# A change to a kernel

A Trainium2 kernel in Tile. Each change is traced through the code before it is run; then its result is given, and at the end why.

## The inputs

From the reference program:

~~~python
D_MODEL = 2048
BATCH = 1
SEQ = 512
DEPTH = 1
DEC_BATCH = 1
DEC_SEQ = 64
PAST_LEN = 128
CHUNK = 64
N_META = 16
Q_BLOCK = 128
EPS = 1e-6
N_DIFF_HEADS = 8
DIFF_HEAD_DIM = 64
DIFF_V_DIM = 2 * DIFF_HEAD_DIM
D_DIFF_QK = N_DIFF_HEADS * 2 * DIFF_HEAD_DIM
D_DIFF = N_DIFF_HEADS * DIFF_V_DIM
DIFF_SCALE = DIFF_HEAD_DIM ** -0.5
N_MLA_HEADS = 8
MLA_NOPE_DIM = 128
MLA_ROPE_DIM = 64
MLA_V_DIM = 128
MLA_Q_LORA = 512
MLA_KV_LORA = 256
D_MLA = N_MLA_HEADS * MLA_V_DIM
MLA_SCALE = (MLA_NOPE_DIM + MLA_ROPE_DIM) ** -0.5
ROPE_THETA = 10000.0
D_MIX = D_DIFF + D_MLA
D_IN = 2 * D_DIFF_QK + D_DIFF + MLA_Q_LORA + MLA_KV_LORA + MLA_ROPE_DIM
OFF_K = D_DIFF_QK
OFF_V = 2 * D_DIFF_QK
OFF_CQ = OFF_V + D_DIFF
OFF_CKV = OFF_CQ + MLA_Q_LORA
OFF_KR = OFF_CKV + MLA_KV_LORA
REL_BUCKETS = 32
REL_MAX_DIST = 128
D_FF = ((8 * D_MODEL // 3 + 255) // 256) * 256
kernel_name = 'hymba_diff_mla_streaming_encoder_step'
~~~

The reference program's inputs, by name, type and shape:

~~~text
x_prompt: float32 [1, 512, 2048]
x_sample: float32 [1, 64, 2048]
cache_diff_k: float32 [1, 1, 128, 8, 2, 64]
cache_diff_v: float32 [1, 1, 128, 8, 128]
cache_mla_ckv: float32 [1, 1, 128, 256]
cache_mla_krope: float32 [1, 1, 128, 64]
meta_tokens: float32 [16, 2048]
rel_bias: float32 [32, 8]
norm_attn_g: float32 [1, 2048]
w_in: float32 [1, 2048, 3904]
diff_lambda: float32 [1, 4, 64]
diff_subln_g: float32 [1, 128]
mla_q_norm_g: float32 [1, 512]
mla_w_uq: float32 [1, 512, 1536]
mla_kv_norm_g: float32 [1, 256]
mla_w_ukv: float32 [1, 256, 2048]
w_out: float32 [1, 2048, 2048]
norm_ffn_g: float32 [1, 2048]
ffn_w_gate: float32 [1, 2048, 5632]
ffn_w_up: float32 [1, 2048, 5632]
ffn_w_down: float32 [1, 5632, 2048]
final_norm_g: float32 [2048]
~~~

## The kernel

This version passes the check below. Parts that the changes do not touch are left out, as marked.

~~~python
import itertools
import math
from contextlib import ExitStack
import numpy as np
import concourse.bass as bass
import concourse.tile as tile
from concourse import mybir
from concourse._compat import with_exitstack
F32 = mybir.dt.float32
F32R = mybir.dt.float32r
AF = mybir.ActivationFunctionType
ALU = mybir.AluOpType
# ... lines 13 to 15 left out
P = 128
D = 2048
KC = D // P
SEQ, NM, NS, PAST = 512, 16, 64, 128
# ... lines 20 to 22 left out
TH = T // 2
TP = T + PAST
QH = TQ // 2
TPH = TP // 2
H = 8
DH = 64
# ... lines 29 to 35 left out
NREL = 656
OFF_K, OFF_V, OFF_CQ, OFF_CKV, OFF_KR = 1024, 2048, 3072, 3584, 3840
WR_BUFS, WH_BUFS, Z_BUFS, OT_BUFS = 2, 2, 3, 4
HELD = 2
class Streams:
    def __init__(self):
        self.now = 0.0
        self.live = []
        self.slots = {}
    def bank(self, name, bufs):
        self.slots[name] = [0.0] * bufs
    def take(self, name):
        free = self.slots[name]
        while not free or free[0] > self.now:
            yield max(free[0] - self.now, 0.01) if free else 0.1
        free.pop(0)
    def give(self, name, delay):
        self.slots[name].append(self.now + delay)
        self.slots[name].sort()
    def spawn(self, rank, gen, after=()):
        e = dict(rank=rank, gen=gen, ready=self.now, after=list(after), done=False)
        self.live.append(e)
# ... lines 58 to 76 left out
class OrderedTensorEngine:
    def __init__(self, tc, streams):
        self.tc, self.streams, self.pe = tc, streams, tc.nc.tensor
    def matmul(self, out, lhsT, rhs, start, stop):
        n = int(np.prod(rhs.shape[1:]))
        self.streams.now += max(n, 256) * (0.00042 if rhs.dtype == F32R else 0.00168)
        self.tc.keep_in_program_order(self.pe.matmul(out, lhsT, rhs, start=start, stop=stop))
# ... lines 84 to 96 left out
def encoder_step(
    ctx: ExitStack,
    tc: tile.TileContext,
    x_prompt, x_sample, cache_k, cache_v, cache_ckv, cache_kr, meta, rel_bias,
    g_attn, w_in, lam_p, g_sub, g_q, w_uq, g_kv, w_ukv, w_out, g_ffn, w_gate, w_up, w_down, g_fin,
    c_onehot, c_cos, c_sin, c_rot, c_ident, c_kmask, c_qmask,
    y_prompt, y_sample, nk_p, nv_p, nckv_p, nkr_p, nk_s, nv_s, nckv_s, nkr_s,
):
    nc = tc.nc
    V, S, Q, G = Engine(tc, nc.vector), Engine(tc, nc.scalar), Engine(tc, nc.sync), nc.gpsimd
    st = Streams()
    PE = OrderedTensorEngine(tc, st)
    cp = ctx.enter_context(tc.tile_pool(name="cp", bufs=1))
# ... lines 110 to 125 stand in the diff
        V.tensor_tensor(lo, src, f32(hi), op=ALU.subtract)
    def split(hi, lo, src):
        S.activation(hi, src, AF.Copy)
        sub_lo(lo, src, hi)
    def split_scaled(hi, lo, src, g):
        S.activation(hi, src, AF.Copy, scale=g)
        V.scalar_tensor_tensor(lo, src, g, f32(hi), op0=ALU.mult, op1=ALU.subtract)
    def rsqrt(r, v):
        S.activation(r, v, AF.Ln)
        S.activation(r, r, AF.Exp, scale=-0.5)
        V.tensor_tensor(v, v, r, op=ALU.mult)
        V.scalar_tensor_tensor(v, v, -0.5, r, op0=ALU.mult, op1=ALU.mult)
        V.scalar_tensor_tensor(r, v, 1.5, r, op0=ALU.add, op1=ALU.mult)
    def weights(src, kcs, cols, pool=None):
        pool = pool or wp
        wr = pool.tile([P, kcs, cols], F32, name="wr", tag="wr", bufs=WR_BUFS)
        load(wr, src)
        wh = pool.tile([P, kcs, cols], F32R, name="wh", tag="wh", bufs=WH_BUFS)
        wl = pool.tile([P, kcs, cols], F32R, name="wl", tag="wl", bufs=WH_BUFS)
        split(wh, wl, wr)
        return wh, wl
    def mm3(outs, wh, wl, xh, xl, start, stop):
        n = len(outs)
        for p, (w, x) in enumerate(((wh, xh), (wh, xl), (wl, xh))):
            for i in range(n):
                PE.matmul(outs[i], w, x[i], start=start and p == 0, stop=stop and p == 2)
    def halves(ap):
        n = ap.shape[1] // 2
        return [ap[:, 0:n], ap[:, n:2 * n]]
    def project(ps, wsrc, xs):
        n = xs[0][0].shape[1] // 2
        for hf in range(2):
            wh, wl = weights(
                wsrc[hf * 8 * P:(hf + 1) * 8 * P, :].rearrange("(k p) c -> p k c", p=P), 8, P)
            for k in range(8):
                kc = hf * 8 + k
                mm3([ps[:, 0, 0:n], ps[:, 1, 0:n]], wh[:, k, :], wl[:, k, :],
                    halves(xs[kc][0]), halves(xs[kc][1]), kc == 0, kc == KC - 1)
                yield 0
    def project_stacked(ps, wsrc, xs):
        n = xs[0][0].shape[1] // 2
        for hf in range(2):
            wr = wp.tile([P, 8, P], F32, name="wr", tag="wr", bufs=WR_BUFS)[:, :, 0:DH]
            load(wr, wsrc[hf * 8 * P:(hf + 1) * 8 * P, :].rearrange("(k p) c -> p k c", p=P))
            w = wp.tile([P, 8, P], F32R, name="wh", tag="wh", bufs=WH_BUFS)
            split(w[:, :, 0:DH], w[:, :, DH:P], wr)
            for k in range(8):
                kc = hf * 8 + k
                for j, x in enumerate(xs[kc]):
                    for i, xi in enumerate(halves(x)):
                        PE.matmul(ps[:, i, 0:n], w[:, k, :], xi, start=kc + j == 0, stop=kc + j == KC)
                yield 0
    def probabilities_times_values(pt_b, p5, vkeys, vpast, pool, tbanks, pso, pace, done):
        def evac(name, src, rows, cols):
            hi = pool.tile([P, cols], F32R, name=name + "h", tag="pkh", bufs=3)
            lo = pool.tile([P, cols], F32R, name=name + "l", tag="pkl", bufs=3)
            split(hi[0:rows], lo[0:rows], src[0:rows, 0:cols])
            return hi, lo
        def times_values(n, p, c0):
            rows = p[0].shape[0]
            vh, vl = (v[0:rows] for v in vkeys[n])
            ph, pl = p
            for m, (a, b) in enumerate(((vh, ph), (vh, pl), (vl, ph))):
                PE.matmul(po[:, c0:c0 + ph.shape[1]], a, b, start=(n == 0 and m == 0), stop=(n == 3 and m == 2))
        def cut(pair, rows, c0, c1):
            return tuple(t[0:rows, c0:c1] for t in pair)
        yield from st.take("po")
        po = pso.tile([P, 512], F32, name="po", tag="po")
        last = []
        for g, blocks in enumerate((((0, 0), (0, 1), (0, 2), (0, 3)), ((1, 0), (1, 1), (1, 2), (1, 3)),
# ... lines 196 to 198 left out
            bank, tbank = tbanks[g % len(tbanks)]
            yield from st.take(bank)
            tp = tbank()
            for n, (t, b) in enumerate(blocks):
                PE.transpose(tp[:, n * P:(n + 1) * P], pt_b[b][:, t * P:(t + 1) * P], ident)
            w = len(blocks) * P
            if g == 3:
                PE.transpose(tp[:, w:w + NS], p5[:, OWN:OWN + P], ident[0:NS, 0:NS])
                PE.transpose(tp[0:OWN, w + NS:w + 2 * NS], p5[:, 0:OWN], ident[0:NS, 0:NS])
                w += NS
            pair = evac(f"pk{g}", tp, P, w)
            if g == 3:
                own = [pool.tile([P, NS], F32R, name="p5" + x) for x in "hl"]
                split(own[0][0:OWN], own[1][0:OWN], tp[0:OWN, w:w + NS])
# ... lines 213 to 220 left out
            st.give(bank, 1.9)
# ... lines 222 to 224 left out
        done(po, 0, SEQ)
        st.give("po", 1.2)
        yield pace
        yield from st.take("po")
        po5 = pso.tile([P, 512], F32, name="po", tag="po")
        n = 0
        for (vh, vl), (ph, pl) in ((vpast, cut(pair, P, 256, 256 + NS)),
                                   ([v[0:OWN] for v in vkeys[4]], cut(own, OWN, 0, NS))):
            for a, b in ((vh, ph), (vh, pl), (vl, ph)):
                PE.matmul(po5[:, 0:NS], a, b, start=(n == 0), stop=(n == 5))
                n += 1
        done(po5[:, 0:NS], SEQ, TQ)
        st.give("po", 1.0)
    def scores(b, sp, passes):
# ... lines 239 to 244 left out
        for bank, w, k0 in pieces:
            for i, (q, k) in enumerate(passes):
                PE.matmul(sp[0:n, bank, 0:w], q[:, q0:q0 + n], k[:, k0:k0 + w],
                          start=i == 0, stop=i == len(passes) - 1)
        if flat:
            return n, W, sp[0:n, 0, 0:W], lambda t: t
        return n, W, sp[0:n, :, 0:W // 2], lambda t: t.rearrange("p (a b) -> p a b", a=2)
    def ev(ps, n=TH):
# ... lines 253 to 256 left out
    def sum_squares(bank, tiles, tile_of):
        n = tiles[0].shape[1]
        total = None
        for z in tiles:
# ... lines 261 to 263 left out
            if total is None:
# ... lines 265 to 268 left out
        yield from st.take(bank)
        pq = PSUMS[bank]()
        for i in range(2):
            PE.matmul(pq[:, i, 0:n // 2], ones, total[:, i * (n // 2):(i + 1) * (n // 2)], start=True, stop=True)
        return pq
    xspill = dp.tile([KC, P, TQ], F32, name="xspill")
    x1spill = dp.tile([KC, P, TQ], F32, name="x1spill")
    x2spill = dp.tile([KC, P, TQ], F32, name="x2spill")
# ... lines 277 to 279 left out
    mspill = [dp.tile([P, TQ], F32, name=f"mspill{h}") for h in range(KC)]
    kmask = dp.tile([P, TP], F32, name="kmask")
    qmask = dp.tile([P, TQ], F32, name="qmask")
    trow = dp.tile([H, NREL], F32, name="trow")
    tsk = dp.tile([H, P, NREL], F32, name="tsk")
    def skewed(h, first, rows, cols):
        return bass.AP(tsk.tensor, tsk.offset + h * P * NREL + first, [[NREL - 1, rows], [1, cols]])
    with ExitStack() as ph:
        xp = ph.enter_context(tc.tile_pool(name="xp", bufs=1))
        az = ph.enter_context(tc.tile_pool(name="az", bufs=1))
        pj = ph.enter_context(tc.tile_pool(name="pj", bufs=2, space=PSUM))
        pss = ph.enter_context(tc.tile_pool(name="pss", bufs=1, space=PSUM))
        pst = ph.enter_context(tc.tile_pool(name="pst", bufs=1, space=PSUM))
        pso = ph.enter_context(tc.tile_pool(name="pso", bufs=1, space=PSUM))
        def pjt():
            return pj.tile([P, 2, 512], F32, name="ps", tag="ps")
        def sbig(name="sp"):
            return pss.tile([P, 2, 512], F32, name=name, tag="sp")
        PSUMS.update(ps=pjt, sp=sbig)
        def tbank(name="tp"):
            return pst.tile([P, 512], F32, name=name, tag="tp")
# ... lines 301 to 304 left out
        LATE = ((9, "h"), (13, "h"), (13, "l"), (15, "h"), (15, "l"), (12, "h"), (12, "l"), (14, "h"), (14, "l"),
                (11, "l"), (9, "l"), (11, "h"), (10, "h"), (10, "l"), (8, "h"), (8, "l"))
        x = {}
        for k, w in [(k, "h") for k in range(7)] + list(LATE) + [(k, "l") for k in range(7)] + [(7, "h"), (7, "l")]:
            x[k, w] = x_room(k, w, f"x{w}{k}")
        xh, xl = [[x[k, w] for k in range(KC)] for w in "hl"]
        xs1 = list(zip(xh, xl))
        xsq = [(a[:, NM:T], b[:, NM:T]) for a, b in xs1]
        rb = az.tile([P, T], F32, name="rb", tag="rb")
        lamv = az.tile([P, 2], F32, name="lamv")
# ... lines 315 to 321 stand in the diff
        with tc.tile_pool(name="xn", bufs=1) as xn, tc.tile_pool(name="xc", bufs=1, side="right") as xc:
            gains = xn.tile([P, P], F32, name="gains")
            V.memset(gains, 0.0)
# ... lines 325 to 344 stand in the diff
                    elif j == 4:
                        load(t[0:NM, :], x_prompt[SEQ - NM:SEQ, cs])
# ... lines 347 to 353 stand in the diff
                    both = sbig("pxt").rearrange("p a b -> p (a b)")
                    parts = [(both[:, 0:T], slice(0, T))]
                    outs = [both[:, o:o + n] for o, n in tok]
                else:
                    main, rest = tbank("pxa"), pso.tile([P, 512], F32, name="pxb", tag="po")
                    parts = [(main, slice(0, SEQ)), (rest[:, 0:OWN], slice(SEQ, T))]
                    outs = [main[:, o:o + n] for o, n in tok[:4]] + [rest[:, 0:OWN]]
                for j, (o, n) in enumerate(tok):
                    PE.transpose(outs[j], xt_in[cg, j][0:n, k * P:(k + 1) * P], ident[0:n, 0:n])
                xt = xn.tile([P, T], F32, name="xt", tag="xt", bufs=7)
                g = gA[:, kc:kc + 1]
                for src, c in parts:
                    split_scaled(xh[kc][:, c], xl[kc][:, c], src, g)
                    V.tensor_copy(xt[:, c], src)
                store(xspill[kc], xt[:, NM:T])
            def squares(cg, js):
                for j in js:
                    n = tok[j][1]
                    S.activation(junk[0:n], xt_in[cg, j][0:n], AF.Square, accum_out=ssp[0:n, j, cg:cg + 1])
            def raw_weights(pool, r0, c0):
                wr = pool.tile([P, 8, P], F32, name="wr", tag="wr", bufs=WR_BUFS)
                load(wr, w_in[r0:r0 + 8 * P, c0:c0 + P].rearrange("(k p) c -> p k c", p=P))
                return wr
            def split_raw(pool, wr):
                wh = pool.tile([P, 8, P], F32R, name="wh", tag="wh", bufs=WH_BUFS)
# ... lines 379 to 386 stand in the diff
            load_x(3)
            lamt = xc.tile([P, 4, DH], F32, name="lamt")
            load(lamt, lam_p.rearrange("a b -> (a b)").unsqueeze(0).to_broadcast([P, 4 * DH]).rearrange(
                "p (a b) -> p a b", a=4))
            pg = tbank("pg")
            PE.transpose(pg[:, 0:P], gains, ident)
            gT = cp.tile([P, rows], F32, name="gT")
# ... lines 394 to 413 stand in the diff
                    ws.append(split_raw((wp, xn)[kc // 2 - 2], raws[kc // 2]))
                elif kc == 8:
                    store(trow, trs)
                elif kc == 10:
                    ws.append(split_raw(wp, raws[4]))
                for i, ps in enumerate((psq, psk)):
                    wh, wl = ws[kc // 8 * 2 + i]
                    c0, n = ((NM, QH), (0, TH))[i]
                    mm3([ps[:, 0, 0:n], ps[:, 1, 0:n]], wh[:, kc % 8, :], wl[:, kc % 8, :],
                        halves(xh[kc][:, c0:T]), halves(xl[kc][:, c0:T]), kc == 0, kc == KC - 1)
            psv = sbig("psv")
            def first_values(hf):
                wh, wl = ws[4 + hf]
                for k in range(8):
                    kc = 8 * hf + k
                    mm3([psv[:, 0, 0:TH], psv[:, 1, 0:TH]], wh[:, k, :], wl[:, k, :],
                        halves(xh[kc]), halves(xl[kc]), kc == 0, kc == KC - 1)
# ... lines 431 to 436 left out
            ws.append(split_raw(wp, raws[5]))
            pb = [tbank("prb"), pso.tile([P, 512], F32, name="prb", tag="po")]
            for j, (o, n) in enumerate(tok):
                PE.matmul(pb[j // 4][:, o % SEQ:o % SEQ + n], rc[0:n, j:j + 1].to_broadcast([n, P]),
                          ident[0:n, 0:n], start=True, stop=True)
            for p, c in zip(pb, (slice(0, SEQ), slice(SEQ, T))):
# ... lines 443 to 453 left out
            for h in range(H):
                Q.dma_start(tsk[h], trow[h:h + 1, :].to_broadcast([P, NREL]))
# ... lines 456 to 461 left out
        both = [slice(0, DH), slice(DH, P)]
# ... lines 463 to 469 left out
            return kv.tile([P, 6, P], dtype, name=name, tag=tag, bufs=2)
        qs = [[[zl.tile([P, TQ], F32R, name=f"q{i}{c}{s}", tag=f"q{i}{c}{s}") for s in "sz"] for c in range(2)]
              for i in range(2)]
        for i in range(2):
            for c in range(2):
                G.memset(f32(qs[i][c][1][both[1 - c], :]), 0.0)
        pt_b = [ap.tile([P, P * (b + 2)], F32, name=f"p{b}") for b in range(4)]
        for b in range(4):
            G.memset(pt_b[b][:, NM + P * (b + 1):P * (b + 2)], 0.0)
# ... lines 479 to 484 stand in the diff
                PE.transpose(pa[:, j * P:(j + 1) * P], src32[:, j * P:(j + 1) * P], ident)
            na = ap.tile([P, 4, P], F32, name="na", tag="na")
# ... lines 487 to 492 stand in the diff
            PE.transpose(pb[0:OWN, 0:P], src32[:, SEQ:T], ident)
            nb = ap.tile([OWN, P], F32, name="nb", tag="nb")
            S.activation(nb, pb[0:OWN, 0:P], AF.Copy)
            store(dst_p[SEQ:SEQ + NM, :], nb[0:NM, :])
            store(dst_s, nb[NM:OWN, :])
            keep(na, nb)
            st.give("tp", 1.5)
        def split_keys(khs, kl, c0, src):
            n = src.shape[1]
            for c, kh in enumerate(khs):
                for r in both:
                    S.activation(kh[r, c0:c0 + n], src[both[c], :], AF.Copy)
                sub_lo(kl[both[c], c0:c0 + n], src[both[c], :], kh[both[c], c0:c0 + n])
        def keys(h, z, khs, kl):
            c = slice(h * P, (h + 1) * P)
            ck = ap.tile([P, P], F32, name="ck", tag="ck", bufs=2)
            load(ck, cache_k[:, c])
            yield 2.0
            yield from natural(z, nk_p[:, c], nk_s[:, c], lambda na, nb: None)
            yield from st.take("tp")
            pk = tbank("pck")
            PE.transpose(pk[:, 0:P], ck, ident)
            split_keys(khs, kl, T, pk[:, 0:P])
            st.give("tp", 2.0)
            yield 2.0
        def values(h, z, vh, vl):
            c = slice(h * P, (h + 1) * P)
            cv = ap.tile([P, P], F32, name="cv", tag="ck", bufs=2)
            load(cv, cache_v[:, c])
            split(vh[:, 5, :], vl[:, 5, :], cv)
            yield 1.2
            def keep(na, nb):
                split(vh[:, 0:4, :], vl[:, 0:4, :], na)
                split(vh[0:OWN, 4, :], vl[0:OWN, 4, :], nb)
            yield from natural(z, nv_p[:, c], nv_s[:, c], keep)
            yield 1.5
        def diff_attend(h, khs, kl, vh, vl):
            bias = ap.tile([P, 528], F32, name="bias")
            load(bias, skewed(h, 127, P, 528))
            G.memset(bias[0:64, 464:528], -BIG)
            bias5 = ap.tile([NS, P + NS], F32, name="bias5")
            load(bias5[:, 0:NS], skewed(h, 527, NS, NS))
            load(bias5[:, NS:NS + P], skewed(h, 399, NS, P))
            yield 3.0
            for b in range(5):
                ls = ap.tile([P, 2], F32, name="ls", tag="ls", bufs=4)
                es = []
                for c in range(2):
                    yield from st.take("sp")
# ... lines 542 to 550 left out
                    es.append(e)
                    st.give("sp", 1.2 + 0.0015 * W)
# ... lines 553 to 564 left out
            yield from probabilities_times_values(
                pt_b, p5, [(vh[:, t, :], vl[:, t, :]) for t in range(5)],
                (vh[:, 5, :], vl[:, 5, :]), ap, [("tp", tbank)], pso, 1.0,
                lambda po, lo_, hi_: S.activation(o32[:, lo_:hi_], po, AF.Copy))
# ... lines 569 to 571 left out
            yield from st.take("sp")
            pq = sbig("pq")
            for i in range(2):
                PE.matmul(pq[:, i, 0:QH], ones, sq[:, i * QH:(i + 1) * QH], start=True, stop=True)
# ... lines 576 to 579 left out
            if h < H - 1:
                store(mspill[h], o32)
            else:
                yield [released[h]]
                mix_rooms(h)
                split(mixh[h], mixl[h], o32)
            st.give("sp", 1.7)
            yield 2.0
        def key_latent_norm():
            pq = yield from sum_squares("sp", zs[4:6], ztile)
            v = ztile("v")
            V.tensor_scalar(hv(v), ev(pq), 1.0 / KVL, EPS, op0=ALU.mult, op1=ALU.add)
            st.give("sp", 1.5)
# ... lines 593 to 597 left out
            for j in range(5):
                o, n = tok[j]
                yield from st.take("tp")
                pn = tbank("pn")
                for i in range(2):
                    PE.transpose(pn[0:n, i * P:(i + 1) * P], zs[4 + i][:, o:o + n], ident)
                nn = ap.tile([P, 4, P], F32, name="nn", tag="na").rearrange("p a b -> p (a b)")
# ... lines 605 to 609 left out
                st.give("tp", 1.5)
# ... lines 611 to 613 left out
        att = [None] * H
        scored = [dict(done=False) for _ in range(H)]
        def projections():
            for h in range(H):
                ps = psq if h == 0 else pjt()
                if h:
                    yield from project(ps, w_in[:, h * P:(h + 1) * P], xsq)
# ... lines 621 to 630 left out
                ps = pjt() if h else psk
                if h:
                    yield from project(ps, w_in[:, OFF_K + h * P:OFF_K + (h + 1) * P], xs1)
# ... lines 634 to 641 left out
                ps = pjt() if h else psv
                if h:
                    yield from project(ps, w_in[:, OFF_V + h * P:OFF_V + (h + 1) * P], xs1)
# ... lines 645 to 648 left out
                if h == 0:
                    st.give("sp", 1.5)
                if h == H - 1:
                    st.spawn(2, latent_keys(), [scored[H - 1], att[H - 2]])
# ... lines 653 to 656 left out
            for i in (4, 5, 6, 0, 1):
                off = OFF_CQ + i * P
                ps = pjt()
                if i == 6:
                    yield from project_stacked(ps, w_in[:, OFF_KR:OFF_KR + DH], xs1)
                else:
                    yield from project(ps, w_in[:, off:off + P], xs1 if i > 3 else xsq)
# ... lines 664 to 671 left out
                elif i > 3:
                    V.tensor_tensor(hv(zs[i]), ev(ps), hv(rb), op=ALU.mult)
                    if i == 5:
                        key_norm.append(st.spawn(2, key_latent_norm()))
                else:
                    yield [scored[H - 2]]
                    query_latent(i, query_columns(ps))
            off = OFF_CQ + 2 * P
            ps = [pjt(), pjt()]
            for g in range(4):
                wh, wl = weights(w_in[g * 4 * P:(g + 1) * 4 * P, off:off + 2 * P].rearrange(
# ... lines 683 to 772 left out
        def latent_keys():
# ... lines 774 to 799 left out
            st.give("tp", 3.0)
# ... lines 801 to 808 left out
            yield from st.take("tp")
            pn = tbank("pn")
            for j, (o, n) in enumerate(tok):
                PE.transpose(pn[0:n, j * DH:(j + 1) * DH], kr[both[0], o:o + n], ident[0:DH, 0:DH])
            nn = ap.tile([P, 4, P], F32, name="nn", tag="na").rearrange("p a b -> p (a b)")
            V.tensor_copy(nn[:, 0:4 * DH], pn[:, 0:4 * DH])
            V.tensor_copy(nn[0:OWN, 4 * DH:5 * DH], pn[0:OWN, 4 * DH:5 * DH])
            st.give("tp", 1.5)
# ... lines 817 to 824 left out
        def latent_room():
# ... lines 826 to 828 left out
            aq.append(ph.enter_context(tc.tile_pool(name="aq", bufs=1, side="right", reuse_waits="tile")))
            for i in range(2):
# ... lines 831 to 835 left out
                probs.append((pb, p5))
            for i, tag in enumerate(("vl", "vh", "vl")):
                km_rooms.append(values_room(tag, f"km{i}").rearrange("p a b -> p (a b)")[:, 0:TP])
            km_rooms.append(aq[0].tile([P, TP], F32R, name="km3"))
            kw.append(aq[0].tile([P, 4, P], F32R, name="kw"))
            named["done"] = True
        km_rooms, kw = [], []
        def mix_out(first_out):
            for i in range(KC):
                if i == KC - HELD:
# ... lines 846 to 848 left out
                bank = "sp" if i in (0, 2) else "ps"
                yield from st.take(bank)
                ps = pjt() if bank == "ps" else sbig("pso")
                for k in range(8):
                    if i + k == 7:
                        yield [att[H - 1]]
# ... lines 855 to 860 left out
                load(x, xspill[i])
                V.tensor_tensor(hv(x, TQ), hv(x, TQ), ev(ps, QH), op=ALU.add)
                store(x1spill[i], x)
                st.give(bank, 1.5)
        prepared = dict(done=False)
        def q_project(wh, wl, name):
            yield from st.take("ps")
            ps = pjt()
# ... lines 869 to 876 left out
            st.give("ps", 1.5)
            return z
        w_uq4 = w_uq.rearrange("(k p) (h c) -> p k h c", p=P, h=H)
        w_ukv4 = w_ukv.rearrange("(k p) (h c) -> p k h c", p=P, h=H)
        turns = itertools.cycle(((9, "l"), (11, "h")))
        def weights4(src, shape, whole=True):
            n = int(np.prod(shape[1:]))
            def tile_at(k, w, dtype):
                t = x_room(k, w, "mw", dtype)[:, 0:n]
                if len(shape) == 3:
                    return t.rearrange("p (k c) -> p k c", k=shape[1])
                return t.rearrange("p (k a c) -> p k a c", k=shape[1], a=shape[2])
            wr = tile_at(*next(turns), F32)
            for k in range(shape[1]):
                load(wr[:, k], src[:, k])
            wh, wl = (tile_at(10, w, F32R) for w in "hl") if whole else (kw[0][:, 0:2, :], kw[0][:, 2:4, :])
            split(wh, wl, wr)
            return wh, wl
        def rotary_queries(j):
            wh, wl = weights4(w_uq4[:, :, 2 * j:2 * j + 2, 128:192], [P, 4, 2, 64])
            z = yield from q_project(wh, wl, "zq")
# ... lines 898 to 907 left out
        def pair_values(j):
# ... lines 909 to 911 left out
            for i, (o, n) in enumerate(tok + [(T, PAST)]):
                yield from st.take("tp")
                pv = tbank("pv")
# ... lines 915 to 917 left out
                split(vh[0:n, i, :], vl[0:n, i, :], pv[0:n, 0:256])
                st.give("tp", 1.6)
                yield 0.5
            valued[j].update(done=True, v=(vh, vl))
        def queries_keys(h):
            wh, wl = weights4(w_uq4[:, :, h, 0:P], [P, 4, P])
            z = yield from q_project(wh, wl, "zn")
            qnh, qnl = (x_room(14 + h % 2, w, f"qn{w}")[:, 0:TQ] for w in "hl")
            split(qnh, qnl, z)
            yield 0.5
            wh, wl = weights4(w_ukv4[:, :, h, 0:P], [P, 2, P], whole=False)
            yield from st.take("ps")
            ps = pjt()
# ... lines 931 to 937 left out
            split(kv3(kmh), kv3(kml), ps[:, :, 0:TPH])
            st.give("ps", 2.5)
            return (qnh, qnl), (kmh, kml)
        def latent_attend(h, qn, km):
# ... lines 942 to 944 left out
            for b in range(5):
                bank = "ps" if h == H - 1 and b % 2 else "sp"
                yield from st.take(bank)
                n, W, view, vw = scores(b, sbig() if bank == "sp" else pjt(), [
# ... lines 949 to 952 left out
                V.tensor_reduce(nm[0:n], view, axis=AX.XY if len(view.shape) == 3 else AX.X, op=ALU.max, negate=True)
# ... lines 954 to 957 left out
                st.give(bank, 1.2 + 0.002 * W)
# ... lines 959 to 963 left out
            c = slice(i * P, (i + 1) * P)
            o32 = x_room(9, "h", "o32", F32)[:, 0:TQ]
            tbanks = [("tp", tbank)] + [("sp", lambda: sbig("tp2")[:, 0, :])] * (h == H - 1)
            yield from probabilities_times_values(
                pb, p5, [(vh[:, t, c], vl[:, t, c]) for t in range(5)],
                (vh[:, 5, c], vl[:, 5, c]), aq[0], tbanks, pso, 0.0,
                lambda po, lo_, hi_: S.activation(o32[:, lo_:hi_], po, AF.Copy))
            store(mspill[8 + h], o32)
        lat = [None] * H
        asked = [dict(done=False) for _ in range(H)]
        valued = [dict(done=False) for _ in range(H // 2)]
        def heads():
            yield 4.5
            for j in range(H // 2):
                zr = yield from rotary_queries(j)
                for i in range(2):
                    h = 2 * j + i
                    if j:
                        yield [asked[h - 2]]
                    rotary_parts(i, zr)
                    if h == 0:
                        yield [named]
                    qk = yield from queries_keys(h)
                    lat[h] = st.spawn(h, latent_attend(h, *qk), [asked[h - 1]] if h else [])
                    yield 0.5
                if j:
# ... lines 990 to 996 stand in the diff
    PE = nc.tensor
    wp_cm.__exit__(None, None, None)
    def pool(name, side="left"):
        cm = tc.tile_pool(name=name, bufs=1, side=side, reuse_waits="tile")
        return cm.__enter__(), lambda: cm.__exit__(None, None, None)
    bc, close_bc = pool("bc", "right")
    rw, close_rw = pool("rw")
    sq2 = rw.tile([P, TQ], F32, name="sq2", tag="rows", bufs=2)
    rb2 = rw.tile([P, TQ], F32, name="rb2", tag="rows", bufs=2)
# ... lines 1006 to 1021 left out
        pin(V.tensor_tensor(lo, src, f32(hi), op=ALU.subtract))
# ... lines 1023 to 1031 left out
        for p, src in ((1, b11), (2, b21), (3, b22), (5, t5), (6, t6), (4, t4), (7, t7)):
            operand(m, p, src)
            yield
    def load_raw(pool, src, r0, nk, c0, bufs, tag="raw"):
        r = pool.tile([P, nk, 256], F32, name="raw", tag=tag, bufs=bufs)
        load(r, src[r0:r0 + nk * P, c0:c0 + 256].rearrange("(k p) c -> p k c", p=P))
# ... lines 1038 to 1042 left out
    def weight_tiles(wpool, n):
        if n == 8 or not spare:
            both = [wpool.tile([P, 8, P], F32R, name=x, tag=x, bufs=2) for x in ("wh", "wl")]
            if n == 8:
                return both
            spare.append([w[:, 4:8, :] for w in both])
            return [w[:, 0:4, :] for w in both]
        return spare.pop()
    def winograd(wpool, spool, raws, slots, take, banks=None, engine=V, step=lambda: None, stag=("ws", 3),
                 chain=()):
        first, last = not banks, take is not None
        banks = {} if banks is None else banks
        def split_weights(n, srcs):
            wh, wl = weight_tiles(wpool, n)
            k = 0
            for s in srcs:
                split(wh[:, k:k + s.shape[1], :], wl[:, k:k + s.shape[1], :], s)
                k += s.shape[1]
            return wh, wl
        def subtotal(n, engine, op, xs, ys):
            w = spool.tile([P, n, P], F32, name="ws", tag=stag[0], bufs=stag[1])
            k = 0
            for i in range(max(len(xs), len(ys))):
                m = min(x[i].shape[1] for x in (xs, ys) if len(x) > i)
                pick = lambda z: z[i] if len(z) > i and z[i].shape[1] == m else z[0][:, k:k + m, :]
# ... lines 1068 to 1070 left out
        vs = [r.rearrange("p (m t) (f c) -> p t f m c", t=2, f=2) for r in raws]
        n = sum(v.shape[3] for v in vs)
# ... lines 1073 to 1087 left out
        for p, name in chain or [(p, p) for p in ORDER]:
# ... lines 1089 to 1092 left out
            for k in range(n):
                hi, lo = operands[slots[k], p]
                for x in (hi, lo):
                    PE.matmul(banks[p], wh[:, k, :], x, start=first and new and k == 0 and x is hi, stop=False,
                              skip_group_check=not new)
            for k in range(n):
                hi, lo = operands[slots[k], p]
                PE.matmul(banks[p], wl[:, k, :], hi, start=False, stop=last and k == n - 1,
                          skip_group_check=not new)
            if last:
                take(p, banks)
            step()
    ma, close_ma = pool("ma")
    for tag, cols, bufs in (("x", TQ, 3), ("xg", TQ, 2), ("bs", QH, 4), ("wr", 4 * P, WR_BUFS),
                            ("wh", 4 * P, WH_BUFS), ("wl", 4 * P, WH_BUFS)):
        ma.tile([P, cols], F32, name=tag, tag=tag, bufs=bufs)
    mx, close_mx = pool("mx")
    mixed = [[mx.tile([P, TQ], F32R, name=f"m{w}{h}") for w in "hl"] for h in reversed(range(H))][::-1]
# ... lines 1111 to 1114 left out
    ws = {}
# ... lines 1116 to 1119 left out
    def fetch(n):
        if n < 2 * KC:
            i, r0 = n // 2, 1024 + n % 2 * 512
            src = w_out[r0:r0 + 512, i * P:(i + 1) * P].rearrange("(k p) c -> p k c", p=P)
            if n < 2:
                wr, wh, wl = (bc.tile([P, 2, QH], t, name=f"b{p}_5").rearrange("p a b -> p (a b)")[
                    :, 0:4 * P].rearrange("p (k c) -> p k c", k=4) for p, t in zip(((2, 4, 5), (6, 3, 7))[n], (F32, F32R, F32R)))
                G.dma_start(wr, src)
                split(wh, wl, wr)
                ws[n] = wh, wl
            else:
                ws[n] = weights(src, 4, P, pool=ma)
    def mix_times(i, ps, ks):
        for k in ks:
            wh, wl = ws[2 * i + k // 4]
            mm3(ps, wh[:, k % 4, :], wl[:, k % 4, :], halves(mixh[k]), halves(mixl[k]), k == 0, k == H - 1)
    V.ordered = S.ordered = True
    fetch(0)
    for h in range(H):
        if h == 3:
            fetch(1)
        elif h == H - 1:
            fetch(2)
            fetch(3)
        (G if h < H - 1 else Q).dma_start(f32(mixl[h]), mspill[8 + h])
        S.activation(mixh[h], f32(mixl[h]), AF.Copy)
        V.tensor_tensor(mixl[h], f32(mixl[h]), f32(mixh[h]), op=ALU.subtract)
    V.ordered = S.ordered = False
    early = [[pmt()[:, 0:QH] for _ in range(2)] for _ in range(2)]
    for i in range(KC):
        x = ma.tile([P, TQ], F32, name="x", tag="x", bufs=3)
        load(x, x1spill[i])
        if i == 0:
            for j in range(2):
                mix_times(j, early[j], range(H - 1))
        if i < 2:
            ps = early[i]
            mix_times(i, ps, range(H - 1, H))
            fetch(4 + i)
        else:
            ps = [pmt()[:, 0:QH] for _ in range(2)]
            for hf in range(2):
                mix_times(i, ps, range(4 * hf, 4 * hf + 4))
                ws.pop(2 * i + hf)
                fetch(2 * i + hf + 2)
# ... lines 1165 to 1173 left out
        S.activation(xg, x, AF.Copy, scale=gF[:, i:i + 1])
# ... lines 1175 to 1198 left out
    def combined(c11, c12, c21, c22, chain):
# ... lines 1200 to 1210 left out
        def take(p, banks):
            if p == 1:
                room = fb.tile([P, 2, QH], F32, name="s", tag="parts", bufs=2)
                s.update({1: room[:, 0, :], 2: room[:, 1, :]})
                S.activation(s[1], banks[1], AF.Copy)
            elif p == 6:
                V.tensor_tensor(s[2], s[1], banks[6], op=ALU.add)
                V.tensor_tensor(c12, s[2], banks[5], op=ALU.add)
            elif p == 3:
                V.tensor_tensor(c12, c12, banks[3], op=ALU.add)
            elif p == 7:
                V.tensor_tensor(s[2], s[2], banks[7], op=ALU.add)
                V.tensor_tensor(c22, s[2], banks[5], op=ALU.add)
                V.tensor_tensor(c21, s[2], banks[4], op=ALU.add)
            elif p == 2:
                V.tensor_tensor(c11, s[1], banks[2], op=ALU.add)
# ... lines 1227 to 1242 left out
        pin(V.tensor_tensor(lo, f32(lo), f32(hi), op=ALU.subtract))
# ... lines 1244 to 1315 left out
    for u in range(FC // 2):
        out = {}
        for which, wsrc in (("g", w_gate), ("u", w_up)):
            first = turn == 0
            raws = []
# ... lines 1321 to 1327 left out
            take = combined(*quarters(c[:, 0, :], c[:, 1, :]), chain)
            ending = u == FC // 2 - 1 and which == "u"
            if ending:
# ... lines 1331 to 1336 left out
                def take(p, banks):
                    combine(p, banks)
                    if p in (2, 7, 3, 4):
                        q = {2: 0, 3: 1, 4: 2, 7: 3}[p]
                        G.tensor_tensor(w[q], w[q], g[q], op=ALU.mult)
# ... lines 1342 to 1410 left out
    def down_rows(m0, n, d, slots, step):
        raws = fetched.pop((m0, d))
        y11, y12, y21, y22 = *y[2 * d], *y[2 * d + 1]
        parts = {1: (y11,), 5: (y22,), 6: (y12,), 2: (y11,), 7: (y22,), 3: (y12,), 4: (y21,)}
        def take(p, banks):
            for c in parts[p]:
                V.tensor_tensor(c, c, banks[p], op=ALU.add)
        winograd(fw, fs, raws, slots, take, step=step, chain=CHAIN)
# ... lines 1419 to 1422 left out
    def squares(i, h):
        alone = i == 0 or h and i > KC - 4
        t, c = room(names if alone else sums)[:, 0:QH], y[i][h]
        if h or i % 2 == 0:
            S.activation(t, c, AF.Square)
        else:
            G.tensor_tensor(t, c, c, op=ALU.mult)
        S.activation(c, c, AF.Copy, scale=gE[:, i:i + 1])
        if alone:
            sqs[h].append(t)
        else:
            G.tensor_tensor(sqs[h][0], sqs[h][0], t, op=ALU.add)
    def finish(h, ahead):
# ... lines 1436 to 1442 left out
        held = []
# ... lines 1444 to 1458 left out
        for i, (q, j) in enumerate(groups):
# ... lines 1460 to 1466 left out
            cs = slice(q * 512, (q + 1) * 512)
# ... lines 1468 to 1474 left out
    for bi, n in enumerate(blocks):
        slots = [(first + k) % 8 for k in range(n)]
# ... lines 1477 to 1505 left out
        else:
# ... lines 1507 to 1512 left out
            names, rows = iter(free[:-6]), (itertools.cycle(free[-6:]), iter(free))
# ... lines 1514 to 1570 left out
def kernel(**inputs):
# ... lines 1572 to 1575 left out
    def add(name, a):
        arrays[name] = a
        args.append(nc.dram_tensor(name, a.shape, mybir.dt.from_np(a.dtype), kind="ExternalInput").ap())
    for name, shape in _INS.items():
# ... lines 1580 to 1582 left out
    for i, (shape, _) in enumerate(_OUTS):
        args.append(nc.dram_tensor(f"out_{i}", shape, F32, kind="ExternalOutput").ap())
# ... lines 1585 to 1588 left out
~~~

## The check

Each version is built for the chip and then run in the instruction-level simulator with its race detector on. The run must end, and the outputs must be finite and agree with the reference within bounds. A version can fail by a data race, a semaphore race, a deadlock, NaN or inf, wrong values, a read of memory that it has not written, or a refusal by the build. The simulator fills memory that was never written with NaN and refuses most reads of bytes that still belong to an earlier tile. Tile gives a tile its slot at its first write; tiles of one tag take their slots in the order in which the code first writes them, while other ready work may be reordered; a deadlock over slots is found when the kernel is built.

## Change 1, to the kernel above

~~~diff
--- before.py
+++ after.py
@@ -110,16 +110,11 @@
     dp = ctx.enter_context(tc.tile_pool(name="dp", bufs=1, space=DRAM))
     wp_cm = tc.tile_pool(name="wp", bufs=2)
     wp = wp_cm.__enter__()
-    S.preload_act_table_set("natural_log_exp_and_others")
     def load(dst, src):
         Q.dma_start(dst, src)
     def store(dst, src):
         Q.dma_start(dst, src)
-    def const(name, shape, src):
-        t = cp.tile(shape, F32, name=name)
-        load(t, src)
-        return t
-    ident = const("ident", [P, P], c_ident)
+    ident = cp.tile([P, P], F32, name="ident")
     def f32(ap):
         return ap.bitcast(F32)
     def sub_lo(lo, src, hi):
@@ -315,7 +310,6 @@
         ones = cp.tile([P, P], F32, name="ones")
         V.memset(ones, 1.0)
         tok = [(P * j, P) for j in range(4)] + [(SEQ, OWN)]
-        ptr = pjt()
         psq, psk, psv = pjt(), pjt(), None
         for e in (V, S, Q):
             e.ordered = True
@@ -325,20 +319,25 @@
             rows = 0
             for g in (g_attn, g_ffn, g_fin, g_q, g_kv, g_sub):
                 n = g.shape[0] // P
-                load(gains[rows:rows + n, :], g.rearrange("(c p) -> c p", p=P))
+                S.dma_start(gains[rows:rows + n, :], g.rearrange("(c p) -> c p", p=P))
                 rows += n
+                if g is g_attn:
+                    S.dma_start(ident, c_ident)
             oh = xc.tile([32, NREL], F32, name="oh")
-            load(oh, c_onehot)
+            S.dma_start(oh, c_onehot)
             rbt = xc.tile([32, H], F32, name="rbt")
-            load(rbt, rel_bias)
+            S.dma_start(rbt, rel_bias)
+            S.preload_act_table_set("natural_log_exp_and_others")
             ssp = az.tile([P, 5, 4], F32, name="ssp")
             V.memset(ssp, 1.0)
             junk = xn.tile([P, 512], F32, name="junk")
             xt_in = {}
-            def load_x(cg):
-                cs = slice(cg * 512, (cg + 1) * 512)
+            def load_x(cg, c0=0, c1=512):
+                cs = slice(cg * 512 + c0, cg * 512 + c1)
                 for j, (o, n) in enumerate(tok):
-                    t = xn.tile([P, 512], F32, name="xn", tag=f"xn{j}", bufs=4)
+                    if c0 == 0:
+                        xt_in[cg, j] = xn.tile([P, 512], F32, name="xn", tag=f"xn{j}", bufs=4)
+                    t = xt_in[cg, j][:, c0:c1]
                     if j == 0:
                         load(t[0:NM, :], meta[:, cs])
                         load(t[NM:P, :], x_prompt[0:P - NM, cs])
@@ -347,7 +346,6 @@
                         load(t[NM:OWN, :], x_sample[:, cs])
                     else:
                         load(t, x_prompt[o - NM:o - NM + n, cs])
-                    xt_in[cg, j] = t
             def transpose_x(kc):
                 cg, k = kc // 4, kc % 4
                 if kc % 2 == 0:
@@ -379,8 +377,17 @@
                 wl = pool.tile([P, 8, P], F32R, name="wl", tag="wl", bufs=WH_BUFS)
                 split(wh, wl, wr)
                 return wh, wl
-            load_x(0)
-            raws = [raw_weights(wp, 0, 0), raw_weights(xn, 0, OFF_K)]
+            def first_weights(hf):
+                for i, c0 in enumerate((0, OFF_K)):
+                    if not hf:
+                        raws.append((wp, xn)[i].tile([P, 8, P], F32, name="wr", tag="wr", bufs=WR_BUFS))
+                    load(raws[i][:, 4 * hf:4 * hf + 4, :], w_in[4 * hf * P:4 * (hf + 1) * P, c0:c0 + P].rearrange(
+                        "(k p) c -> p k c", p=P))
+            raws, ws = [], []
+            load_x(0, 0, 256)
+            first_weights(0)
+            load_x(0, 256, 512)
+            first_weights(1)
             load_x(1)
             raws += [raw_weights(wp, 8 * P, 0), raw_weights(xn, 8 * P, OFF_K)]
             load_x(2)
@@ -394,20 +401,28 @@
             V.tensor_copy(gT, pg[:, 0:rows])
             gA, gF, gE, gq, gkv, g08 = (gT[:, a:b] for a, b in ((0, 16), (16, 32), (32, 48), (48, 52), (52, 54), (54, 55)))
             trs = xc.tile([H, NREL], F32, name="trs")
-            for i, (a, b) in enumerate(((0, 512), (512, NREL))):
-                PE.matmul(ptr[0:H, i, 0:b - a], rbt, oh[:, a:b], start=True, stop=True)
-                V.tensor_copy(trs[:, a:b], ptr[0:H, i, 0:b - a])
-            squares(0, range(5))
+            def relative_biases():
+                for i, (a, b) in enumerate(((0, 512), (512, NREL))):
+                    ptr = tbank("ptr")
+                    PE.matmul(ptr[0:H, 0:b - a], rbt, oh[:, a:b], start=True, stop=True)
+                    V.tensor_copy(trs[:, a:b], ptr[0:H, 0:b - a])
+            def split_first(i, hf):
+                if not hf:
+                    ws.append([(wp, xn)[i].tile([P, 8, P], F32R, name=x, tag=x, bufs=WH_BUFS) for x in ("wh", "wl")])
+                c = slice(4 * hf, 4 * hf + 4)
+                split(ws[i][0][:, c, :], ws[i][1][:, c, :], raws[i][:, c, :])
             transpose_x(0)
-            ws = [split_raw(wp, raws[0])]
+            split_first(0, 0)
+            split_first(1, 0)
             transpose_x(1)
-            ws.append(split_raw(xn, raws[1]))
             for kc in range(KC):
-                if kc:
-                    if kc + 1 < KC:
-                        transpose_x(kc + 1)
-                if kc > 3:
-                    squares(kc // 4, ((), (0,), (1, 2), (3, 4))[kc % 4])
+                if kc and kc + 1 < KC:
+                    transpose_x(kc + 1)
+                if kc in (1, 2):
+                    split_first(kc - 1, 1)
+                if kc == 3:
+                    relative_biases()
+                squares(kc // 4, ((), (0,), (1, 2), (3, 4))[kc % 4])
                 if kc in (2, 5):
                     raws.append(raw_weights(wp, kc // 5 * 8 * P, OFF_V))
                 if kc in (4, 6):
@@ -479,6 +494,7 @@
         p5 = ap.tile([NS, OWN + P], F32, name="p5")
         G.memset(p5[:, 0:NM], 0.0)
         def natural(src32, dst_p, dst_s, keep):
+            yield from st.take("na")
             yield from st.take("tp")
             pa = tbank("pna")
             for j in range(4):
@@ -487,6 +503,7 @@
             V.tensor_copy(na, pa.rearrange("p (j c) -> p j c", j=4))
             store(dst_p[0:SEQ, :].rearrange("(j p) c -> p j c", p=P), na)
             st.give("tp", 1.9)
+            st.give("na", 5.5)
             yield 1.0
             yield from st.take("tp")
             pb = tbank("pnb")
@@ -990,7 +1007,7 @@
                     yield [lat[2 * j - 1]]
                 yield from pair_values(j)
             prepared["done"] = True
-        for name, n in (("ps", 0), ("sp", 0), ("tp", 1), ("po", 1)):
+        for name, n in (("ps", 0), ("sp", 0), ("tp", 1), ("po", 1), ("na", 1)):
             st.bank(name, n)
         st.spawn(9, projections())
         st.run()
~~~

### Trace

1. Hunks in order.
   - Hunk 1: the table preload and `const` go, and `ident` becomes a bare `cp` tile.
   - Hunk 2: `ptr = pjt()` goes (tag `ps`, two slots of two banks).
   - Hunk 3: gains, `ident`, `oh` and `rbt` load from `S`, with the preload after them. `load_x` gains a column range.
   - Hunk 4: the late `xt_in` assignment goes.
   - Hunk 5: `first_weights` loads `raws[0]` and `raws[1]` in halves, between halves of x group 0.
   - Hunk 6: `relative_biases` uses `tbank`, `split_first` splits half weights, and `squares` for group 0 moves into the loop.
   - Hunks 7 and 8: `natural` takes and gives a new name, "na".
   - Hunk 9: that name gets one slot.

2. Is `ident` written before it is read? `S.dma_start(ident, c_ident)` is traced inside the gains loop after the first gain. The first printed reader is `PE.transpose(pg[:, 0:P], gains, ident)`, traced after `load_x(3)`. The DMA is an ordinary tile write and the transpose a tile read, so a full-count wait is generated. The Trainium skill (DMA page) allows plain DMAs from ACT as HWDGE. `c_ident` is F32 into F32, so there is no cast.

3. Do the gains rows agree? The loop fills 16+16+16+4+2+1 = 55 rows of `gains`, after `V.memset(gains, 0.0)`. The DMAs overwrite memset bytes, which gives a tracked WAW. `PE.transpose` reads all 128 rows, and the memset covers rows 55 to 127. This closes.

4. Is the preload still in front of every activation? `S.ordered` is already true, so it stays in place behind the DMAs on ACT. The first printed activations are in `transpose_x(0)` and `split_first`, both later. How the `Engine` wrapper handles this call when ordered is in left-out lines. It already wraps `dma_start` for the ordered `Q`, and nothing printed shows a refusal.

5. Does any line still call `const`? No printed line does. The left-out lines cannot be searched, so this remains a small open point.

6. `load_x(0, 0, 256)` gives `cs` = 0:256. With `c0 == 0` it creates `xt_in[0, j]` for five j and writes columns 0:256. `load_x(0, 256, 512)` gives `cs` = 256:512, skips creation and writes columns 256:512 of the same tiles. Both sides are 256 wide. For j=4, rows 0:16 and 16:80 are written, and the readers use `[0:n]` with n = 80. Groups 1 to 3 use the defaults. Each tag has 4 tiles for 4 slots, so there is no reuse.
   Does an early transpose read unwritten columns? `transpose_x(0)` and `(1)` read columns 0:128 and 128:256. `(2)` reads 256:384, and that load is traced earlier. All the bytes are there.

7. `first_weights(0)`: for i=0 a wp tile gets chunks 0:4 from rows 0:512 of column block 0. For i=1 an xn tile gets the same rows of block `OFF_K`. `first_weights(1)` fills chunks 4:8 from rows 512:1024. Each destination is [128, 4, 128], and 512 rows rearranged with p=P give [128, 4, 128]. `raws` therefore holds indices 0 and 1. The next statement adds 2 and 3, kc=2 adds 4 and kc=5 adds 5. The readers `raws[kc // 2]` at kc 4 and 6 take 2 and 3, and `raws[4]` and `raws[5]` match.

8. Do the raw slots deadlock on ordered `Q`? The wp `wr` tag has 2 slots, held by raws[0] and raws[2]. raws[4] is loaded at kc=2 and needs raws[0] free. Its last reader is `split_first(0, 1)` at kc=1, earlier in V and S order. raws[5] at kc=5 needs raws[2], which is split at kc=4. In xn only raws[1] and raws[3] appear. There is no backward wait.

9. `split_first` by hand. Calls (0,0) and (1,0) append `ws[0]` and `ws[1]` and fill chunks 0:4. At kc=1 comes (0,1), and at kc=2 (1,1). The matmuls at kc=0..3 read `wh[:, kc % 8, :]` for chunks 0..3, and kc=4 reads chunk 4, filled by then. The second half writes into a tile whose first half is being read, but at disjoint bytes. If tracking were coarser, the result would be only a wait on matmuls already issued ahead. At kc=10 the third wp `wh` tile reuses `ws[0]`, last read at kc=7, as `ws[kc // 8 * 2 + i]` shows. No cycle arises.

10. PSUM: `psq` and `psk` now take both `ps` slots at once. No other `pjt()` use is printed before head 1. Which bank does `relative_biases` meet? At kc=3 `transpose_x(4)` has used `sbig` and `po` follows odd kc only, while `tp` was last used by `transpose_x(3)` at kc=2, whose reads are traced. First ptr: `ptr[0:H, 0:512]`, exactly 2 KiB, one bank. Second ptr: 144 columns. The second matmul waits for the first `V.tensor_copy`, which depends only on the first matmul, so V order and PE order agree. `transpose_x(5)` at kc=4 takes `tp` after the second copy. Both matmuls use `start=True` and accumulate nothing further, so stale has_written bits do not matter.

11. Is `trs` complete before `store(trow, trs)`? Columns 0:512 and 512:656 are written at kc=3, and the store is at kc=8. Moving the block past the first matmuls is harmless, since `psq` and `psk` groups are open in other banks.

12. `squares` for group 0: kc=0 gives (), kc=1 j=0, kc=2 j=1,2 and kc=3 j=3,4. All five columns of `ssp[:, :, 0]` are written. Groups 1 to 3 use the same tuple as before. `accum_out` overwrites memset bytes, and the 1.0 fill still covers rows beyond 80.

13. "na": `natural` takes na, then tp, and gives both before its second tp take. Can two streams hold each other? A holder of na waits only for tp, and a holder of tp in `natural` waits for nothing before giving it. The printed lines show no na take while tp is held. Each natural gives na exactly once, and `st.bank(..., ("na", 1))` is set up before `st.run()`.

14. Could the na tile reuse deadlock through ordered PE? `keep(na, nb)` reads na after the second half. A second natural traced in between would copy into na's slot, waiting for that keep's read of na, and the `pb` transpose would sit later on PE behind the second one's `tp`; but that read of na does not need `pb`, so the wait does not close a cycle. The new gate delays a second natural by 5.5 after the give, while tp returns after 1.9, so the first stream normally reaches its pb first. The gate removes interleavings that were possible before. `nn` users in `key_latent_norm` and `latent_keys` bypass the gate, but start late in the projections.

15. Does the added delay hold z too long (Z_BUFS = 3)? One `project` issues 96 matmuls of 256 modelled columns or more, at least about 10 units. For head 0 values enter near 2 and keys near 8, with pb near 10, while q of head 1 drains only after about 10 to 12 and can reuse q0's room. Margins look adequate, though `run` and parts of `projections` are left out.

16. Weighing. No unwritten read, missing wait or illegal operand was found. Remaining risks are a left-out `const` caller, the ordered preload call, and a slot cycle from shifted stream timing. The riskiest new access is the chunk 4:8 weights read at kc=4, closed by `if kc in (1, 2): split_first(kc - 1, 1)`. The forecast is that the version will pass.

Verdict before the run: it passes the check (chance of passing: 83 in 100).

### Result

The version passed the check. It also gave the right result on a Trainium2 chip.

## Why change 1 passed

A near version deadlocked:

~~~text
DeadlockException: Deadlock detected!
Tile ps_144 (needed by I-358, InstMatmult from kernel.py::83) is waiting for a slot of tag 'ps' (without tag= or offset=, a tile's tag is its name) of pool 'pj' (bufs=2); all of that tag's slots are held by ps_145, ps_146.
If the tiles on a line above must be live at the same time, raise bufs= for their tag or give some of them another tag.
  line 1602, in kernel: with tile.TileContext(nc) as tc:
~~~

From that version to this one:

~~~diff
--- before.py
+++ after.py
@@ -311,5 +311,4 @@
         V.memset(ones, 1.0)
         tok = [(P * j, P) for j in range(4)] + [(SEQ, OWN)]
-        ptr = pjt()
         psq, psk, psv = pjt(), pjt(), None
         for e in (V, S, Q):
@@ -405,6 +404,7 @@
             def relative_biases():
                 for i, (a, b) in enumerate(((0, 512), (512, NREL))):
-                    PE.matmul(ptr[0:H, i, 0:b - a], rbt, oh[:, a:b], start=True, stop=True)
-                    V.tensor_copy(trs[:, a:b], ptr[0:H, i, 0:b - a])
+                    ptr = tbank("ptr")
+                    PE.matmul(ptr[0:H, 0:b - a], rbt, oh[:, a:b], start=True, stop=True)
+                    V.tensor_copy(trs[:, a:b], ptr[0:H, 0:b - a])
             def split_first(i, hf):
                 if not hf:
~~~

The place most easily broken is `relative_biases()`, which now runs at kc = 3. By then the kc = 0 matmuls have made the first writes to `psq` and `psk`, which fill tag `ps` (bufs=2) and stay open until the kc = 15 products.

The near version kept `ptr = pjt()`. A tile gets its slot at its first write, so creating `ptr` before the other two reserved nothing. Its message fits: `ps_144` waits for a slot of `ps` while `ps_145` and `ps_146` hold all of them. By creation order these are likely `ptr`, `psq` and `psk`. TensorE work is kept in program order, so the later matmuls that would finish `psq` and `psk` stand behind the waiting one.

Here `ptr = tbank("ptr")` takes the one-bank `tp` tag. Its earlier users, `pg` and the odd `transpose_x` calls, are already evacuated, and each `V.tensor_copy` frees it for the next matmul and for `transpose_x(5)`. The first piece, 512 F32 columns, fills exactly one 2 KiB bank.

Before change 1 the `ptr` matmuls came ahead of the kc loop, so `ptr` was written and released before both accumulators were needed. The rule comes from the check's text on slots and from the message. The near version produced no program, so nothing of it reached a chip.

The trace in hindsight. Step 10 decided it: it placed `psq` and `psk` in both `ps` slots and showed that each `ptr` in `tp` is freed by its copy before the next user. It did not say what would have happened had `ptr` stayed in `ps`. The counts hold: 55 gain rows, 96 matmuls per `project`, and columns 0:512 and 512:656 of `trs`. Steps 4, 5 and 15 rested on left-out lines, and the times in step 15 (near 2, 8 and 10) were estimates. The pass settles for this build the doubts about a remaining `const` caller, the preload call, and a slot cycle from the "na" gate. The chip result supports the numbers; the simulator alone would not settle them.

To carry over. When a PSUM tile's first write moves later in the ordered TensorE stream, count which tiles of its tag are first written before it and still open there. Where the tile was created does not matter.
